# A change to a kernel

A Trainium2 kernel in Tile for eight cores. Each change is traced through the code before it is run; then its result is given, and at the end why.

## The inputs

From the reference program:

~~~python
D_MODEL = 1024
BATCH = 1
SEQ = 256
DEPTH = 1
CHUNK = 64
Q_BLOCK = 128
EPS = 1e-6
ROPE_THETA = 10000.0
DIFF_HEADS = 4
DIFF_HEAD_DIM = 64
DIFF_V_DIM = 2 * DIFF_HEAD_DIM
DIFF_WIDTH = DIFF_HEADS * 2 * DIFF_HEAD_DIM
CONV_WIDTH = 512
CONV_K = 3
N_MEM = 256
MEM_HEADS = 4
MEM_HEAD_DIM = 128
MEM_WIDTH = MEM_HEADS * MEM_HEAD_DIM
N_BRANCH = 3
BRANCH_WIDTH = 512
IN_SIZES = (DIFF_WIDTH, DIFF_WIDTH, DIFF_WIDTH,
            CONV_WIDTH, CONV_WIDTH, CONV_WIDTH,
            MEM_WIDTH, N_BRANCH * D_MODEL)
IN_TOTAL = sum(IN_SIZES)
N_EXPERTS = 32
TOP_K = 4
D_FF = D_MODEL
SWIGLU_LIMIT = 7.0
SWIGLU_ALPHA = 1.702
MOE_BLOCK = 256
kernel_name = "hybrid_diffattn_shortconv_memxattn_moe"
_drawn_inputs = setup_float32
def setup_float32(seed: int = 0) -> dict:
    key = jax.random.key(0)
    ks = jax.random.split(key, 26)
    f32 = jnp.float32
    L, D, E = DEPTH, D_MODEL, N_EXPERTS
    def nrm(k, shape, scale):
        return jax.random.normal(k, shape, f32) * scale
    def gain(k, shape):
        return 1.0 + 0.02 * jax.random.normal(k, shape, f32)
    return {
        "x": nrm(ks[0], (BATCH, SEQ, D), 1.0),
        "mem": nrm(ks[1], (BATCH, N_MEM, D), 1.0),
        "g_mix": gain(ks[2], (L, D)),
        "w_in": nrm(ks[3], (L, D, IN_TOTAL), D ** -0.5),
        "g_q_diff": gain(ks[4], (L, DIFF_HEAD_DIM)),
        "g_k_diff": gain(ks[5], (L, DIFF_HEAD_DIM)),
        "lambda_q1": nrm(ks[6], (L, DIFF_HEAD_DIM), 0.1),
        "lambda_k1": nrm(ks[7], (L, DIFF_HEAD_DIM), 0.1),
        "lambda_q2": nrm(ks[8], (L, DIFF_HEAD_DIM), 0.1),
        "lambda_k2": nrm(ks[9], (L, DIFF_HEAD_DIM), 0.1),
        "g_subln": gain(ks[10], (L, DIFF_V_DIM)),
        "conv_w": nrm(ks[11], (L, CONV_K, CONV_WIDTH), CONV_K ** -0.5),
        "g_mem": gain(ks[12], (L, D)),
        "w_mem_kv": nrm(ks[13], (L, D, 2 * MEM_WIDTH), D ** -0.5),
        "g_q_mem": gain(ks[14], (L, MEM_HEAD_DIM)),
        "g_k_mem": gain(ks[15], (L, MEM_HEAD_DIM)),
        "w_branch": nrm(ks[16], (L, N_BRANCH, BRANCH_WIDTH, D), BRANCH_WIDTH ** -0.5),
        "w_out": nrm(ks[17], (L, D, D), D ** -0.5),
        "g_ffn": gain(ks[18], (L, D)),
        "w_router": nrm(ks[19], (L, D, E), D ** -0.5),
        "b_router": nrm(ks[20], (L, E), 0.01),
        "w_gate_up": nrm(ks[21], (L, E, D, 2 * D_FF), D ** -0.5),
        "b_gate_up": nrm(ks[22], (L, E, 2 * D_FF), 0.02),
        "w_down": nrm(ks[23], (L, E, D_FF, D), D_FF ** -0.5),
        "b_down": nrm(ks[24], (L, E, D), 0.02),
    }
def setup_float32(seed=0):
    import zlib
    import numpy as np
    out = dict(_drawn_inputs(seed))
    spreads = {}
    factors = {'g_q_diff': 17.004,
     'g_k_diff': 11.87,
     'lambda_k2': 30.594,
     'g_mem': 5.829,
     'g_q_mem': 6.568,
     'g_k_mem': 8.0,
     'b_gate_up': 5.922,
     'b_down': 28.596,
     'lambda_q1': 64.0,
     'lambda_k1': 4.483,
     'g_subln': 8.0,
     'g_ffn': 3.321,
     'b_router': 7.161}
    for name, (base, spread) in spreads.items():
        noise = np.random.default_rng([zlib.crc32(name.encode()), seed]).standard_normal(out[name].shape)
        drawn = base * np.exp(spread * noise) if base else spread * noise
        out[name] = __import__('jax').numpy.asarray(drawn.astype(out[name].dtype))
    for name, factor in factors.items():
        out[name] = (out[name] * factor).astype(out[name].dtype)
    return out
def setup_inputs():
    return {k: jnp.asarray(v).astype(jnp.bfloat16) for k, v in setup_float32(0).items()}
~~~

## The kernel

This version passes the check below. Parts that the changes do not touch are left out, as marked.

~~~python
import numpy as np
import concourse.bass as bass
import concourse.tile as tile
from contextlib import ExitStack
from concourse import mybir
BF = mybir.dt.bfloat16
HF = mybir.dt.float16
F32 = mybir.dt.float32
U16 = mybir.dt.uint16
I32 = mybir.dt.int32
ACTF = mybir.ActivationFunctionType
OP = mybir.AluOpType
AX = mybir.AxisListType
ET = mybir.EngineType
ALL8 = ("core_a", "core_b", "hbm")
GROUPS = [list(range(8))]
EPS = 1e-6
CAP = 64
NBUF = 25
def input_shard_spec():
    return {
        "w_branch": (None, None, None, ALL8),
        "w_out": (None, ALL8, None),
        "w_gate_up": (None, ALL8, None, None),
        "b_gate_up": (None, ALL8, None),
        "w_down": (None, ALL8, None, None),
        "b_down": (None, ALL8, None),
    }
def _consts():
# ... lines 30 to 43 left out
    iota = np.tile(np.tile(np.arange(64), 2)[None, :], (128, 1))
# ... lines 45 to 58 left out
def kernel(tc, ins, outs):
    nc = tc.nc
    with tc.manual_schedule(engines={ET.SP}):
        _body(tc, nc, ins, outs[0])
def _body(tc, nc, ins, out):
# ... lines 64 to 74 left out
    V, G, S = nc.vector, nc.gpsimd, nc.scalar
    mmul = nc.tensor.matmul
    sync = nc.sync
    def T(pool, shape, dt, name):
        return pool.tile(shape, dt, name=name)
    def bc(ap, n):
        return ap.partition_broadcast(n)
    with ExitStack() as es:
# ... lines 83 to 110 left out
        S.dma_start(out=x_sb[0][:], in_=x[0:128, :])
# ... lines 112 to 126 left out
        def late_loads(arm):
            G.dma_start(out=cF[:], in_=cf_d[:])
            if arm == 1:
                for i, n in enumerate(["lambda_q1", "lambda_k1", "lambda_q2", "lambda_k2"]):
                    G.dma_start(out=lamv[:, i, :], in_=bc(ins[n][0], 128))
                G.dma_start(out=gsub[:], in_=bc(ins["g_subln"][0], 128))
            if arm == 0:
                G.dma_start(out=rowQ[0:1, :], in_=ins["g_q_mem"][:, :])
                G.dma_start(out=rowQ[1:2, :], in_=ins["g_k_mem"][:, :])
        def later_loads():
            G.dma_start(out=br[:], in_=bc(ins["b_router"][0], 64))
            G.dma_start(out=rowB[:], in_=ins["g_ffn"][0].rearrange("(k p) -> k p", p=128))
            G.dma_start(out=wr[:], in_=ins["w_router"][0].rearrange("(k p) e -> p k e", p=128))
            for m in range(2):
                G.dma_start(out=xown[m * 32:m * 32 + 16, :], in_=x[bass.ds(pid * 16 + m * 128, 16), :])
            G.dma_start(out=sel[:].rearrange("p m t -> p (m t)"), in_=sel_d[bass.ds(pid * 128, 128), :])
            G.dma_start(out=bgu[:], in_=ins["b_gate_up"][0])
            for h in range(2):
                G.dma_start(out=bd[64 * h:64 * h + 4, :], in_=ins["b_down"][0])
        with_cols = lambda t, c0, w: t[:, bass.ds(c0, w)].rearrange("(k p) n -> p k n", p=128)
        sync.dma_start(out=wo[:], in_=ins["w_out"][0])
        sync.dma_start(out=wg[:, :, 0, :], in_=with_cols(w_in, pid * 128 + 3584, 128))
        for arm in tc.Switch({ET.SP: role}, 3):
            if arm == 1:
                for s in (1, 0, 2):
                    sync.dma_start(out=seg[s][:, :, 0:128], in_=with_cols(w_in, (pid & 3) * 128 + 512 * s, 128))
            elif arm == 0:
                for m in range(2):
                    sync.dma_start(out=mem_sb[m][:], in_=mem[m * 128:(m + 1) * 128, :])
                sync.dma_start(out=seg[0][:], in_=with_cols(w_in, (pid & 1) * 256 + 3072, 256))
                sync.dma_start(out=seg[1][:], in_=with_cols(w_kv, (pid & 1) * 256, 256))
                sync.dma_start(out=seg[2][:], in_=with_cols(w_kv, (pid & 1) * 256 + 512, 256))
            else:
                for s in (2, 1, 0):
                    sync.dma_start(out=seg[s][:], in_=with_cols(w_in, (pid & 1) * 256 + 1536 + 512 * s, 256))
        for n in range(1, 3):
            sync.dma_start(out=wg[:, :, n, :], in_=with_cols(w_in, pid * 128 + (3584 + 1024 * n), 128))
        sync.dma_start(out=wb[:], in_=ins["w_branch"][0].rearrange("n (c p) d -> p n c d", p=128))
        order = [(e, c) for e in range(2) for c in range(12)]
        order += [(2, c) for c in range(8)] + [(3, c) for c in range(8)]
        order += [(2, c) for c in range(8, 12)] + [(3, c) for c in range(8, 12)]
        stream = []
        slots = {}
        wsrc = [wpool]
        limit = [33]
        def load_next(after=None):
            if len(slots) >= limit[0]:
                return
            e, c = order[len(slots)]
            t = wsrc[0].tile([128, 2048], BF, name="wc")
            if c < 8:
                dst, src = t[:], ins["w_gate_up"][0, e, c * 128:(c + 1) * 128, :]
            elif e < 3:
                k = 2 * (c - 8)
                dst = t[:].rearrange("p (k d) -> p k d", k=2)
                src = ins["w_down"][0, e, k * 128:(k + 2) * 128, :].rearrange("(k p) d -> p k d", p=128)
            else:
                q = c - 8
                dst = t[:].rearrange("p (k d) -> p k d", k=8)
                src = ins["w_down"][0, e, :, q * 256:(q + 1) * 256].rearrange("(k p) d -> p k d", p=128)
            d = sync.dma_start(out=dst, in_=src)
            if len(stream) >= 3:
                tc.add_manual_dep(d.ins, stream[-3].ins.name,
                                  mybir.DependencyInfo(mybir.DependencyClass.Sync, mybir.DependencyReason.DATA),
                                  reason="bounded prefetch")
            if after is not None:
                tc.add_manual_dep(d.ins, after.ins.name,
                                  mybir.DependencyInfo(mybir.DependencyClass.Sync, mybir.DependencyReason.DATA),
                                  reason="the exchange goes first")
            stream.append(d)
            slots[e, c] = dst
        def load_to(n, after=None):
            while len(slots) < n:
                load_next(after)
        def mark(i):
            fl = G.memset(flag[:, i:i + 1], 0.0)
            tc.keep_in_program_order(fl)
            return fl
        load_to(9)
        idB = cB[:, 0:128]
        upB = cB[:, 128:256]
        foldB = cB[:, 256:384].rearrange("p (m c) -> p m c", m=2)
        e64 = cB[0:64, 384:448]
        oneh = cB[0:4, 448:704]
        identF = cF[:, 0:128]
        iotaF = cF[:, 128:256]
        idH = T(sb, [128, 128], HF, "idH")
        oneB = T(sb, [128, 128], BF, "oneB")
        halfs = T(sb, [128, 8], F32, "halfs")
        V.memset(halfs[:], -0.5)
        V.memset(oneB[:], 1.0)
        def rsqrt(dst, src, n, tmp):
            V.tensor_scalar(tmp, src, 1.0 / n, EPS, OP.mult, OP.add)
            G.tensor_tensor(dst, tmp, halfs[0:dst.shape[0], 0:dst.shape[-1]], OP.pow)
        wrF = T(sb, [128, 8, 32], F32, "wrF")
        brF = T(sb, [64, 32], F32, "brF")
        colA = T(sb, [128, 8], F32, "colA")
        colB = T(sb, [128, 8], F32, "colB")
        hT = T(p1, [128, 8, 256], HF, "hT")
        th = T(p1, [128, 3, 256], HF, "th")
        ysend = T(p1, [128, 512], BF, "ysend")
        Y = T(p1, [128, 8, 512], BF, "Y")
        part = T(p1, [128, 2, 1024], BF, "part")
        V.memset(ysend[:], 0.0)
        def col_of(row, n, dst, ps):
            rT = ps.tile([128, 128], BF, name="rT")
            nc.tensor.transpose(rT[:, 0:n], row[0:n, :], idB[0:n, 0:n])
            V.tensor_copy(dst, rT[:, 0:dst.shape[-1]])
        def norm_squares(pool, src, ss, m, tag):
            jA = T(pool, [128, 512], BF, "jA%d" % m + tag)
            jV = T(pool, [128, 512], BF, "jV%d" % m + tag)
            S.activation(jA[:], src[m][:, 0:512], ACTF.Square, accum_out=ss[:, m, 0:1])
            V.scalar_tensor_tensor(jV[:], src[m][:, 512:1024], 1.0, src[m][:, 512:1024], OP.mult, OP.mult, accum_out=ss[:, m, 1:2])
        def norm_scale(pool, ss, tag):
            s1 = T(pool, [128, 2], F32, "s1" + tag)
            r = T(pool, [128, 2], F32, "r" + tag)
            V.tensor_tensor(s1[:], ss[:, :, 0], ss[:, :, 1], OP.add)
            rsqrt(r[:], s1[:], 1024, s1[:])
            return r
        def norm_diag(pool, r, tag):
            dg = T(pool, [128, 2, 2, 128], BF, "dg" + tag)
            for m in range(2):
                V.tensor_scalar(dg[:, m, 0, :], idB, r[:, m:m + 1], None, OP.mult)
                V.scalar_tensor_tensor(dg[:, m, 1, :], idB, r[:, m:m + 1], dg[:, m, 0, :], OP.mult, OP.subtract)
            return dg
        def norm_transpose(src, dg, gcol, dst, ps, ks=range(8), wu=None, wn=256):
            for k in ks:
                xt = ps.tile([128, 256], F32, name="xt")
                if wu is not None:
                    mmul(wu[:, 0:wn], lhsT=junk[:, 0:128], rhs=junk[:, 0:wn], start=True, stop=True)
                for m in range(2):
                    for h in range(2):
                        mmul(xt[:, m * 128:(m + 1) * 128], lhsT=src[m][:, k * 128:(k + 1) * 128], rhs=dg[:, m, h, :], start=h == 0, stop=h == 1)
                if k % 2 == 0:
                    S.mul(dst[:, k, :], xt[:], gcol[:, k:k + 1])
                else:
                    V.tensor_scalar(dst[:, k, :], xt[:], gcol[:, k:k + 1], None, OP.mult)
        def keep_warm(ps, n, name="wu"):
            wu = ps.tile([128, 512], F32, name=name)
            for _ in range(n):
                mmul(wu[:], lhsT=junk[:, 0:128], rhs=junk[:], start=True, stop=True)
        def gates(ps, names=("gp0", "gp1")):
            for n in range(3):
                gp = ps.tile([128, 256], F32, name=names[n % 2])
                for k in range(8):
                    mmul(gp[:], lhsT=wg[:, k, n, :], rhs=hT[:, k, :], start=k == 0, stop=k == 7)
                S.activation(th[:, n, :], gp[:], ACTF.Tanh, scale=0.5)
# ... lines 274 to 278 left out
        for arm in tc.Switch(dis, 3):
            with tc.sbuf_pool(name="ar%d" % arm, bufs=1) as ar:
                with tc.psum_pool(name="psa%d" % arm, bufs=1) as ps, tc.psum_pool(name="psx%d" % arm, bufs=4) as psx:
# ... lines 282 to 289 left out
                    wu = ps.tile([128, 512], F32, name="wu")
                    for _ in range(2 if arm == 1 else 6):
                        mmul(wu[:], lhsT=junk[:, 0:128], rhs=junk[:], start=True, stop=True)
                    col_of(rowA[:], 8, colA[:], ps)
# ... lines 294 to 297 left out
                    if arm == 0:
                        norm_squares(ar, mem_sb, ssm, 1, "m")
                        rm = norm_scale(ar, ssm, "m")
                    norm_transpose(x_sb, dgx, colA, hT, psx, range(0, 4), wu, 512 if arm == 0 else 256)
                    if arm == 0:
                        dgm = norm_diag(ar, rm, "m")
                    norm_transpose(x_sb, dgx, colA, hT, psx, range(4, 8), wu, 512 if arm == 0 else 256)
                    if arm != 1:
                        colR = T(ar, [128, 12], F32, "colR")
                        col_of((rowM if arm == 0 else rowC)[:], 16, colR[:], ps)
                memT_of = None
                if arm == 0:
# ... lines 310 to 313 left out
                elif arm == 0:
                    _memattn(tc, nc, ar, hT, memT, memT_of, seg, colR, identF, idB, idH, ysend, rsqrt, part, rowQ, idB, later_loads, gates)
                else:
                    _conv(tc, nc, ar, hT, seg, colR, pid, ysend)
                if arm == 2:
# ... lines 319 to 321 left out
        with tc.collective(replica_groups=GROUPS, shared_outs=[Y[:]], sems=1) as cc:
# ... lines 323 to 325 left out
            cc.wait_inc(s, inc, acquire=[Y[:]])
        load_to(14, sent)
        P2 = T(sb, [128, 2048], BF, "P2")
        mT = T(p1, [128, 256], BF, "mT")
        with tc.psum_pool(name="ps1", bufs=1) as ps:
# ... lines 331 to 333 left out
            cB_ps = ps.tile([128, 8], BF, name="cBp")
            nc.tensor.transpose(cB_ps[:], rowB[:], idB[0:8, 0:8])
            V.tensor_copy(colB[:], cB_ps[:])
            pr = []
            chunks = [[Y[:, h, 0:256] for h in (4, 5, 2, 3)],
                      [Y[:, 6 + h // 2, (h % 2) * 256:(h % 2) * 256 + 256] for h in range(4)],
                      [Y[:, h // 2, (h % 2) * 256:(h % 2) * 256 + 256] for h in range(4)]]
            for n in range(3):
                bo = ps.tile([128, 256], F32, name="bo%d" % n)
# ... lines 343 to 350 left out
        with tc.psum_pool(name="ps1b", bufs=1) as ps:
            for m in range(2):
                for hf in range(2):
                    wp = ps.tile([128, 512], F32, name="wp%d%d" % (m, hf))
                    mmul(wp[:], lhsT=mT[:, m * 128:(m + 1) * 128], rhs=wo[:, hf * 512:(hf + 1) * 512], start=True, stop=True)
                    dst = part[:, m, hf * 512:(hf + 1) * 512]
                    if hf == 0:
                        S.mul(dst, wp[:], 0.5)
                    else:
                        V.tensor_scalar(dst, wp[:], 0.5, None, OP.mult)
            keep_warm(ps, 16)
        with tc.collective(replica_groups=GROUPS, shared_outs=[P2[:]], sems=1) as cc:
# ... lines 363 to 366 left out
            cc.wait_inc(s, inc, acquire=[P2[:]])
        load_to(22, sent)
        p1s.close()
        p2 = es.enter_context(tc.sbuf_pool(name="p2", bufs=1))
# ... lines 371 to 373 left out
        HU = T(sb, [128, 2, 1024], U16, "HU")
        GU = T(sb, [128, 2, 64], U16, "GU")
        H = HU[:].bitcast(HF)
        x2s = T(p2, [128, 1024], BF, "x2s")
        psA = es.enter_context(tc.psum_pool(name="psA", bufs=1))
        acc = [[psA.tile([128, 512], F32, name="acc%d%d" % (m, hf)) for hf in range(2)] for m in range(2)]
        with tc.psum_pool(name="ps2", bufs=1) as ps, tc.sbuf_pool(name="own", bufs=1) as ow:
            xt = ps.tile([128, 8, 64], F32, name="x2T")
            xq = [ps.tile([64, 512], F32, name="xq%d" % hf) for hf in range(2)]
            lg = ps.tile([64, 32], F32, name="lg")
# ... lines 384 to 395 left out
            with tc.manual_schedule(engines={ET.PE, ET.Activation, ET.DVE}):
# ... lines 397 to 412 left out
                for k in range(0, 8, 4):
                    V.tensor_tensor(xg[:, k:k + 4, :], xt[:, k:k + 4, :], colB[:, k:k + 4].unsqueeze(2).broadcast_to([128, 4, 64]), OP.mult)
                for k in range(8):
                    mmul(lg[:], lhsT=xg[:, k, :], rhs=wrF[:, k, :], start=k == 0, stop=k == 7)
                for hf in range(2):
                    S.mul(send[:, hf * 512:(hf + 1) * 512], xq[hf][:], r[:])
                V.scalar_tensor_tensor(lgs[:], lg[:], r[:], brF[:], OP.mult, OP.add)
                V.max(top[:], lgs[:])
# ... lines 421 to 436 left out
        with tc.collective(replica_groups=GROUPS, shared_outs=[HU[:], GU[:]], sems=2) as cc:
# ... lines 438 to 443 left out
            for i, dst in enumerate((HU, GU)):
                cc.wait_inc(cc.sems[i], inc[i], acquire=[dst[:]])
        load_to(NBUF, sent)
        wpool2 = es.enter_context(tc.sbuf_pool(name="wp2", bufs=6))
        wsrc[0] = wpool2
        load_to(NBUF + 6, sent)
        wsrc[0] = wpool
        xgA = T(p2, [128, 8, CAP], HF, "xgA")
        xgB = T(p2, [128, 8, 3 * CAP], HF, "xgB")
        GT = T(p2, [128, 4, 2, 128], HF, "GT")
        gT4 = T(p2, [128, 2, 128], HF, "gT4")
        go = T(p2, [128, 2, 4], F32, "go")
        goW = T(p2, [128, 2, 128], HF, "goW")
        key = T(p2, [128, 2, 4], F32, "key")
        PA = T(p2, [128, 2, CAP], HF, "PA")
        PB = T(p2, [128, 2, 3, CAP], HF, "PB")
        Pg = T(p2, [128, 2, 4, 2 * CAP], HF, "Pg")
        mkB = T(p2, [128, 2, 4], BF, "mkB")
        full = T(p2, [128, 4], F32, "full")
        most = T(p2, [128, 1], F32, "most")
        over = T(p2, [128, 1], I32, "over")
        kb = T(p2, [128, 2, 3], F32, "kb")
        off = T(p2, [128, 2, 4], F32, "off")
        pieces = ((0, 768), (768, 256))
        po = [T(p2, [128, 2, n], BF, "po%d" % i) for i, (_, n) in enumerate(pieces)]
        P3 = [T(p2, [128, 2 * n], BF, "P3%d" % i) for i, (_, n) in enumerate(pieces)]
        fin = [T(p2, [64, n], BF, "fin%d" % i) for i, (_, n) in enumerate(pieces)]
        O = [T(p2, [128, 2, n], BF, "O%d" % i) for i, (_, n) in enumerate(pieces)]
        yb = [T(p2, [128, 256], BF, "yb%d" % q) for q in range(4)]
        G.memset(goW[:], 0.0)
        for q in range(4):
            G.memset(yb[q][:], 0.0)
        gall = GU[:].bitcast(F32)
        with tc.psum_pool(name="psE", bufs=1) as ps, tc.sbuf_pool(name="ex", bufs=2) as xp:
            V.tensor_copy(go[:], gall[:, :, bass.ds(pid * 4, 4)])
            V.tensor_scalar(mkB[:], go[:], 0.0, None, OP.is_gt)
            V.tensor_scalar(off[:], mkB[:], -1000.0, 1000.0, OP.mult, OP.add)
            pp = ps.tile([128, 3, 4], F32, name="py")
            mmul(pp[:, 0, :], lhsT=upB, rhs=mkB[:, 0, :], start=True, stop=True)
            mmul(pp[:, 1, :], lhsT=upB, rhs=mkB[:, 1, :], start=True, stop=False)
            mmul(pp[:, 1, :], lhsT=oneB[:], rhs=mkB[:, 0, :], start=False, stop=True)
            for m in range(2):
                mmul(pp[:, 2, :], lhsT=oneB[:], rhs=mkB[:, m, :], start=m == 0, stop=m == 1)
            keep_warm(ps, 2, "pg")
            V.tensor_tensor(key[:], pp[:, 0:2, :], off[:], OP.add)
            for m in range(2):
                V.tensor_scalar(PA[:, m, :], iotaF[:, 0:CAP], key[:, m, 0:1], None, OP.is_equal)
            V.tensor_scalar(full[:], pp[:, 2, :], float(CAP), 0.0, OP.is_gt, OP.add, accum_out=most[:])
            gx = [ps.tile([128, 4, CAP], F32, name=n) for n in ("gtp", "pu")]
            for k in range(8):
                for m in range(2):
                    mmul(gx[k // 4][:, k % 4, :], lhsT=H[:, m, k * 128:(k + 1) * 128], rhs=PA[:, m, :], start=k % 4 == 0 and m == 0, stop=m == 1,
                         skip_group_check=True)
            keep_warm(ps, 2, "pg")
            for i in range(2):
                V.tensor_tensor(xgA[:, 4 * i:4 * i + 4, :], gx[i][:], colB[:, 4 * i:4 * i + 4].unsqueeze(2).broadcast_to([128, 4, CAP]), OP.mult)
            for e in range(1, 4):
                for m in range(2):
                    V.tensor_scalar(PB[:, m, e - 1, :], iotaF[:, 0:CAP], key[:, m, e:e + 1], None, OP.is_equal)
            V.tensor_scalar(over[:], most[:], 1.0, None, OP.min)
            for h in range(2):
                G.tensor_copy(goW[:, :, 64 * h:64 * h + 4], go[:])
            for e in range(4):
                for m in range(2):
                    G.tensor_scalar(Pg[:, m, e, :], iotaF[:], key[:, m, e:e + 1], go[:, m, e:e + 1], OP.is_equal, OP.mult)
            acts = {}
            def gate_up_act(e):
                W = [slots[e, c] for c in range(8)]
                xe = (lambda k: xgA[:, k, :]) if e == 0 else (lambda k: xgB[:, k, (e - 1) * CAP:e * CAP])
                pg = ps.tile([128, 8, CAP], F32, name="pg")
                pu = [ps.tile([128, 4, CAP], F32, name=n) for n in ("pu", "gtp")]
                def bias(t, c0, n):
                    for f in range(n):
                        mmul(t[:, f, :], lhsT=bgu[:, c0 + f * 128:c0 + (f + 1) * 128], rhs=oneh[:, e * CAP:(e + 1) * CAP],
                             start=f == 0, stop=False, skip_group_check=True)
                def rows(t, c0, n, k):
                    for f in range(n):
                        mmul(t[:, f, :], lhsT=W[k][:, c0 + f * 128:c0 + (f + 1) * 128], rhs=xe(k), start=False, stop=k == 7,
                             skip_group_check=True)
                def part_of(t, c0, n, free=False):
                    bias(t, c0, n)
                    for k in range(8):
                        rows(t, c0, n, k)
                        if free:
                            load_next()
                parts = ((pg, 0, 8), (pu[0], 1024, 4), (pu[1], 1536, 4))
                if e == 0:
                    for t, c0, n in parts:
                        bias(t, c0, n)
                    for k in range(8):
                        for t, c0, n in parts:
                            rows(t, c0, n, k)
                        load_next()
                    gather_rest()
                else:
                    part_of(*parts[0])
                    part_of(*parts[1])
                gm = xp.tile([128, 8, CAP], HF, name="gm")
                um = xp.tile([128, 8, CAP], HF, name="um")
                tt = xp.tile([128, 8, CAP], HF, name="tt")
                t1 = xp.tile([128, 8, CAP], HF, name="t1")
                ac = acts[e] = xp.tile([128, 8, CAP], BF, name="ac")
                V.tensor_scalar(gm[:], pg[:], 7.0, None, OP.min)
                S.activation(tt[:], gm[:], ACTF.Tanh, scale=0.851)
                for i in range(2):
                    if i == 1 and e:
                        part_of(*parts[2], True)
                    fs = slice(4 * i, 4 * i + 4)
                    V.tensor_scalar(um[:, fs, :], pu[i][:], 7.0, -7.0, OP.min, OP.max)
                    V.scalar_tensor_tensor(t1[:, fs, :], um[:, fs, :], 1.0, gm[:, fs, :], OP.add, OP.mult)
                    V.scalar_tensor_tensor(ac[:, fs, :], tt[:, fs, :], 1.0, t1[:, fs, :], OP.add, OP.mult)
            def gather_rest():
                for kk in range(4):
                    gx = ps.tile([128, 2, 3 * CAP], F32, name=("gtp", "py")[kk % 2])
                    for k in range(2):
                        for m in range(2):
                            mmul(gx[:, k, :], lhsT=H[:, m, (kk * 2 + k) * 128:(kk * 2 + k + 1) * 128],
                                 rhs=PB[:, m, :, :].rearrange("p e c -> p (e c)"), start=m == 0, stop=m == 1)
                    S.mul(xgB[:, kk * 2, :], gx[:, 0, :], colB[:, kk * 2:kk * 2 + 1])
                    V.tensor_scalar(xgB[:, kk * 2 + 1, :], gx[:, 1, :], colB[:, kk * 2 + 1:kk * 2 + 2], None, OP.mult)
            def combine_tables():
                gtp = ps.tile([128, 4, 2, 128], HF, name="gtp")
                for e in range(4):
                    for m in range(2):
                        nc.tensor.transpose(gtp[:, e, m, :], Pg[:, m, e, :], idH[:])
                S.copy(GT[:], gtp[:])
                g4p = ps.tile([128, 2, 128], HF, name="py")
                for m in range(2):
                    nc.tensor.transpose(g4p[:, m, :], goW[:, m, :], idH[:])
                S.copy(gT4[:], g4p[:])
                for m in range(2):
                    for hf in range(2):
                        mmul(acc[m][hf][:], lhsT=gT4[64 * hf:64 * hf + 4, m, :], rhs=bd[64 * hf:64 * hf + 4, hf * 512:(hf + 1) * 512],
                             start=False, stop=False, skip_group_check=True)
            def down_combine(e):
                py = ps.tile([128, 512], F32, name="py")
                for f in range(8):
                    for hf in range(2):
                        mmul(py[hf * 64:(hf + 1) * 64, :], lhsT=acts[e][:, f, :], rhs=slots[e, 8 + f // 2][:, f % 2, hf * 512:(hf + 1) * 512],
                             start=f == 0, stop=f == 7, skip_group_check=True)
                    if f % 2:
                        load_next()
                ye = xp.tile([128, 512], BF, name="ye")
                S.mul(ye[:], py[:], 0.5)
                for m in range(2):
                    for hf in range(2):
                        mmul(acc[m][hf][:], lhsT=GT[hf * 64:(hf + 1) * 64, e, m, :], rhs=ye[hf * 64:(hf + 1) * 64, :],
                             start=False, stop=False, skip_group_check=True)
            gate_up_act(0)
            combine_tables()
            down_combine(0)
            gate_up_act(1)
            down_combine(1)
            gate_up_act(2)
            four = (ET.PE, ET.Activation, ET.DVE, ET.Pool)
            beyond = nc.values_load(over[0:1, 0:1], engines=four, min_val=0, max_val=1)
            scr = [wpool.tile([128, 2048], BF, name="wc") for _ in range(5)]
            sps = [ps.tile([128, 512], F32, name=n) for n in ("pg", "pu", "py")]
            sgt = ps.tile([128, 4, 128], HF, name="gtp")
            def overflow():
                REST = 192
                wX = [scr[0][:, h * 1024:(h + 1) * 1024].rearrange("p (k f) -> p k f", k=8) for h in range(2)]
                wD = scr[1][:].rearrange("p (k d) -> p k d", k=2)
                xs = scr[2][:, 0:1536].bitcast(HF).rearrange("p (k c) -> p k c", k=8)
                ax = scr[3][:, 0:1536].rearrange("p (f c) -> p f c", f=8)
                yx = [scr[3][:, 1536:2048], scr[2][:, 1536:2048]]
                PS = scr[4][:, 0:384].bitcast(HF).rearrange("p (m c) -> p m c", m=2)
                PGS = scr[4][:, 384:768].bitcast(HF).rearrange("p (m c) -> p m c", m=2)
                GTS = scr[4][:, 768:1280].bitcast(HF).rearrange("p (s m t) -> p s m t", s=2, m=2)
                gm, um, tt, t1 = [scr[4][:, 1280 + i * REST:1280 + (i + 1) * REST].bitcast(HF) for i in range(4)]
                chunks = ((0, 128), (128, 64))
                for e in range(4):
                    for b in range(3):
                        V.tensor_scalar(kb[:, :, b], key[:, :, e], -float(CAP + 64 * b), None, OP.add)
                    for m in range(2):
                        for b in range(3):
                            V.tensor_scalar(PS[:, m, b * 64:(b + 1) * 64], iotaF[:, 0:64], kb[:, m, b:b + 1], None, OP.is_equal)
                        V.tensor_scalar(PGS[:, m, :], PS[:, m, :], go[:, m, e:e + 1], None, OP.mult)
                    for k in range(8):
                        gx = sps[1][:, 0:REST]
                        for m in range(2):
                            mmul(gx, lhsT=H[:, m, k * 128:(k + 1) * 128], rhs=PS[:, m, :], start=m == 0, stop=m == 1)
                        V.tensor_scalar(xs[:, k, :], gx, colB[:, k:k + 1], None, OP.mult)
                    for c, (c0, n) in enumerate(chunks):
                        for m in range(2):
                            nc.tensor.transpose(sgt[0:n, 2 * c + m, :], PGS[:, m, c0:c0 + n], idH[:])
                            V.tensor_copy(GTS[0:n, c, m, :], sgt[0:n, 2 * c + m, :])
                    for f in range(8):
                        for h in range(2):
                            c0 = h * 1024 + f * 128
                            G.dma_start(out=wX[h], in_=ins["w_gate_up"][0, e, :, c0:c0 + 128].rearrange("(k p) f -> p k f", p=128))
                            t = sps[0][:, h * REST:(h + 1) * REST]
                            for b in range(3):
                                mmul(t[:, b * 64:(b + 1) * 64], lhsT=bgu[:, c0:c0 + 128], rhs=oneh[:, e * 64:(e + 1) * 64],
                                     start=h == 0 and b == 0, stop=False, skip_group_check=True)
                            for k in range(8):
                                mmul(t, lhsT=wX[h][:, k, :], rhs=xs[:, k, :], start=False, stop=k == 7, skip_group_check=True)
                        V.tensor_scalar(gm, sps[0][:, 0:REST], 7.0, None, OP.min)
                        S.activation(tt, gm, ACTF.Tanh, scale=0.851)
                        V.tensor_scalar(um, sps[0][:, REST:2 * REST], 7.0, -7.0, OP.min, OP.max)
                        V.scalar_tensor_tensor(t1, um, 1.0, gm, OP.add, OP.mult)
                        V.scalar_tensor_tensor(ax[:, f, :], tt, 1.0, t1, OP.add, OP.mult)
                    for c, (c0, n) in enumerate(chunks):
                        for fp in range(4):
                            G.dma_start(out=wD, in_=ins["w_down"][0, e, fp * 256:(fp + 1) * 256, :].rearrange("(k p) d -> p k d", p=128))
                            for j in range(2):
                                f = 2 * fp + j
                                for hf in range(2):
                                    mmul(sps[1 + hf][0:n, :], lhsT=ax[:, f, c0:c0 + n], rhs=wD[:, j, hf * 512:(hf + 1) * 512],
                                         start=f == 0, stop=f == 7, skip_group_check=True)
                        for hf in range(2):
                            S.mul(yx[hf][0:n, :], sps[1 + hf][0:n, :], 0.5)
                        for m in range(2):
                            for hf in range(2):
                                mmul(acc[m][hf][:], lhsT=GTS[0:n, c, m, :], rhs=yx[hf][0:n, :], start=False, stop=False, skip_group_check=True)
            for arm in tc.Switch({t: beyond for t in four}, 2):
                if arm == 1:
                    overflow()
            limit[0] = 48
            load_to(48)
            gate_up_act(3)
            down_combine(2)
            e, ac = 3, acts[3]
            with tc.manual_schedule(engines={ET.PE, ET.Activation, ET.DVE, ET.SP}):
                with tc.collective(replica_groups=GROUPS, shared_outs=[P3[0][:], P3[1][:], O[0][:], O[1][:]], sems=4) as cc:
                    inc = [0] * 4
                    pys = {}
                    def down(q):
                        py = pys[q] = ps.tile([128, 128], F32, name=("py", "pu", "pg", "py")[q])
                        for f in range(8):
                            for h in range(2):
                                mmul(py[h * 64:(h + 1) * 64, :], lhsT=ac[:, f, :], rhs=slots[e, 8 + q][:, f, h * 128:(h + 1) * 128],
                                     start=f == 0, stop=f == 7, skip_group_check=True)
                        S.mul(yb[q][0:64, 0:128], py[0:64, :], 0.5)
                        V.tensor_scalar(yb[q][64:128, 128:256], py[64:128, :], 0.5, None, OP.mult)
                    def combine(q):
                        hf, c1 = q // 2, (q % 2) * 256
                        for m in range(2):
                            mmul(acc[m][hf][:, c1:c1 + 256], lhsT=GT[:, e, m, :], rhs=yb[q][:], start=False, stop=True, skip_group_check=True)
                    def warm(n):
                        wu = ps.tile([128, 512], F32, name="gtp")
                        for _ in range(n):
                            mmul(wu[:], lhsT=junk[:, 0:128], rhs=junk[:], start=True, stop=True)
                    def leave(q):
                        hf, c1 = q // 2, (q % 2) * 256
                        i, c2 = (0, q * 256) if q < 3 else (1, 0)
                        S.copy(po[i][:, 0, c2:c2 + 256], acc[0][hf][:, c1:c1 + 256])
                        V.tensor_copy(po[i][:, 1, c2:c2 + 256], acc[1][hf][:, c1:c1 + 256])
                        if q >= 2:
                            inc[i] = cc.remote_dma_broadcast_einops(P3[i][:], po[i][:].rearrange("p m d -> p (m d)"), remote_sem=cc.sems[i],
                                                                    rearrange="R (S p) f -> S (R p) f")
                    down(0)
                    warm(1)
                    down(1)
                    combine(0)
                    warm(1)
                    down(2)
                    leave(0)
                    combine(1)
                    leave(1)
                    combine(2)
                    leave(2)
                    warm(1)
                    down(3)
                    combine(3)
                    leave(3)
                    warm(2)
                    for i, (c0, n) in enumerate(pieces):
                        cc.wait_inc(cc.sems[i], inc[i], acquire=[P3[i][:]])
                        for c in range(0, n, 512):
                            w = min(512, n - c)
                            fq = ps.tile([64, w], F32, name=("gtp", "pu", "pg")[2 * i + (c > 0)])
                            for m in range(2):
                                mmul(fq[:], lhsT=foldB[:, m, :], rhs=P3[i][:, m * n + c:m * n + c + w], start=m == 0, stop=m == 1)
                            if i == 0:
                                (S.copy if c == 0 else V.tensor_copy)(fin[i][:, c:c + w], fq[:])
                            else:
                                S.copy(fin[i][:, 0:128], fq[:, 0:128])
                                V.tensor_copy(fin[i][:, 128:256], fq[:, 128:256])
                        for m in range(2):
                            inc[2 + i] += cc.remote_dma_broadcast_einops(O[i][:, m, :], fin[i][m * 32:m * 32 + 16, :],
                                                                         remote_sem=cc.sems[2 + i], repeat="R p f -> S (R p) f")
                    for i in range(2):
                        cc.wait_inc(cc.sems[2 + i], inc[2 + i], acquire=[O[i][:]])
                for i, (c0, n) in enumerate(pieces):
                    sync.dma_start(out=out[0].rearrange("(m p) d -> p m d", p=128)[:, :, c0:c0 + n], in_=O[i][:])
def _diff(tc, nc, ar, hT, seg, gqk, gsub, lamv, cs, identF, idB, ysend, rsqrt, later_loads, gates):
    V, G, S = nc.vector, nc.gpsimd, nc.scalar
    mmul = nc.tensor.matmul
    def T(shape, dt, name):
        return ar.tile(shape, dt, name=name)
# ... lines 735 to 749 left out
    with tc.psum_pool(name="pd", bufs=1) as ps:
        pq = [ps.tile([128, 3, 128], F32, name="pq%d" % m) for m in range(2)]
# ... lines 752 to 755 left out
        def rope(m):
            for s in range(2):
                pv = pq[m][:, s, :].rearrange("p (c d) -> p c d", c=2)
                V.tensor_tensor(tA[:, m, s], pv, ca[:, m, s, :].unsqueeze(1).broadcast_to([128, 2, 64]), OP.mult)
                for hh in range(2):
                    V.tensor_tensor(tB[:, m, s, :, hh * 32:hh * 32 + 32], pv[:, :, 32 - hh * 32:64 - hh * 32],
                                    sa[:, m, s, hh * 32:hh * 32 + 32].unsqueeze(1).broadcast_to([128, 2, 32]), OP.mult)
            V.tensor_tensor(fl(tA, m), fl(tA, m), fl(tB, m), OP.add)
        def squares(m):
            V.reduce_sum(st[:, m, :], sqt[:, m], axis=AX.X)
            rsqrt(rs[:, m, :], st[:, m, :], 64, st[:, m, :])
        def scaled(m):
            V.tensor_tensor(fl(tA, m), fl(tA, m), rs[:, m, :].unsqueeze(2).broadcast_to([128, 4, 64]), OP.mult)
            pt = ps.tile([128, 2, 128], F32, name="pt%d" % m)
            for s in range(2):
                nc.tensor.transpose(pt[:, s, :], tA[:, m, s].rearrange("p c d -> p (c d)"), identF)
            S.copy(qT[:, :, m, :], pt[:])
# ... lines 773 to 786 left out
    with tc.psum_pool(name="pd2", bufs=1) as ps:
# ... lines 788 to 793 left out
        scb = [ps.tile([128, 2, 512], F32, name="sc%d" % m) for m in range(2)]
# ... lines 795 to 815 left out
        for m in range(2):
# ... lines 817 to 822 left out
            pa[m] = ps.tile([128, 2, 128], BF, name="pa%d" % m)
# ... lines 824 to 826 left out
        for m in range(2):
            S.copy(aT[:, m:2 * m + 1, :], pa[m][:, 0:m + 1, :])
            po[m] = ps.tile([128, 128], F32, name="po%d" % m)
# ... lines 830 to 835 left out
        py = ps.tile([128, 256], BF, name="pa0")
        for m in range(2):
            V.scalar_tensor_tensor(y[:, m, :], po[m][:], ro[:, m:m + 1], gs[:], OP.mult, OP.mult)
            nc.tensor.transpose(py[:, m * 128:(m + 1) * 128], y[:, m, :], idB)
        S.copy(ysend[:, 0:256], py[:])
def _memattn(tc, nc, ar, hT, memT, memT_of, seg, colR, identF, idB, idH, ysend, rsqrt, part, rowQ, idB_, later_loads, gates):
    V, G, S = nc.vector, nc.gpsimd, nc.scalar
    mmul = nc.tensor.matmul
    def T(shape, dt, name):
        return ar.tile(shape, dt, name=name)
# ... lines 846 to 849 left out
    with tc.psum_pool(name="pm", bufs=1) as ps:
        pp = [ps.tile([128, 2, 2, 128], F32, name="mp%d" % i) for i in range(2)]
        pv = ps.tile([128, 2, 256], F32, name="mpv")
        def project(i, t, sg):
            for m in range(2):
                for k in range(8):
                    mmul(pp[i][:, m].rearrange("p a d -> p (a d)"), lhsT=t[:, k, m * 128:(m + 1) * 128], rhs=seg[sg][:, k, :], start=k == 0, stop=k == 7)
        st = T([128, 2, 2, 2], F32, "mst")
        rs = T([128, 2, 2, 2], F32, "mrs")
        def squares(i):
            sq = part[:, i, :].bitcast(F32)
            S.activation(sq, pp[i][:].rearrange("p m a d -> p (m a d)"), ACTF.Square)
            V.reduce_sum(st[:, i].rearrange("p m a -> p (m a)"), sq.rearrange("p (m d) -> p m d", m=4), axis=AX.X)
            rsqrt(rs[:, i].rearrange("p m a -> p (m a)"), st[:, i].rearrange("p m a -> p (m a)"), 128, st[:, i].rearrange("p m a -> p (m a)"))
        def scaled(i):
# ... lines 865 to 867 left out
            for m in range(2):
                pt = ps.tile([128, 2, 128], F32, name="mpt%d" % m)
# ... lines 870 to 872 left out
                if i == 1:
                    S.mul(dst, pt[:], gc[:])
                else:
                    S.copy(dst, pt[:])
        project(0, hT, 0)
# ... lines 878 to 883 left out
        gqk_t = ps.tile([128, 16], BF, name="mpt0")
# ... lines 885 to 895 left out
    with tc.psum_pool(name="pm2", bufs=1) as ps:
# ... lines 897 to 899 left out
        for j in range(2):
            sc = scs[j] = ps.tile([128, 2, 256], F32, name="msc%d" % j)
# ... lines 902 to 908 left out
        for j in range(2):
            V.reciprocal(sm[:, j, :], sm[:, j, :])
            pTT = pTTs[j] = ps.tile([128, 2, 2, 128], HF, name="pTT%d" % j)
# ... lines 912 to 917 left out
        for j in range(2):
            pT = T([128, 2, 256], HF, "mpT%d" % j)
            S.copy(pT[:].rearrange("p k q -> p (k q)"), pTTs[j][:].rearrange("p k m q -> p (k m q)"))
            po = ps.tile([128, 256], F32, name="mpo%d" % j)
# ... lines 922 to 925 left out
def _conv(tc, nc, ar, hT, seg, colp, pid, ysend):
    V, G, S = nc.vector, nc.gpsimd, nc.scalar
    mmul = nc.tensor.matmul
    cw = ar.tile([128, 3, 2], F32, name="cw")
    for k in range(3):
        V.tensor_copy(cw[:, k, :], colp[:, bass.ds((pid & 1) * 2 + 4 * k, 2)])
    u = ar.tile([128, 2, 258], F32, name="u")
    V.memset(u[:, :, 0:2], 0.0)
    chs = ar.tile([128, 2, 256], F32, name="chs")
    t = ar.tile([128, 2, 256], F32, name="ct")
    with tc.psum_pool(name="pc", bufs=1) as ps:
        pc = [ps.tile([128, 2, 256], F32, name="pc%d" % s) for s in range(3)]
# ... lines 938 to 951 left out
~~~

## The check

Each version is built for the chip and then run in the instruction-level simulator with its race detector on. The run must end, and the outputs must be finite and agree with the reference within bounds. A version can fail by a data race, a semaphore race, a deadlock, NaN or inf, wrong values, a read of memory that it has not written, or a refusal by the build. The simulator fills memory that was never written with NaN and refuses most reads of bytes that still belong to an earlier tile. Tile gives a tile its slot at its first write; tiles of one tag take their slots in the order in which the code first writes them, while other ready work may be reordered; a deadlock over slots is found when the kernel is built.

## Change 1, to the kernel above

~~~diff
--- before.py
+++ after.py
@@ -202,7 +202,7 @@
             fl = G.memset(flag[:, i:i + 1], 0.0)
             tc.keep_in_program_order(fl)
             return fl
-        load_to(9)
+        load_to(10)
         idB = cB[:, 0:128]
         upB = cB[:, 128:256]
         foldB = cB[:, 256:384].rearrange("p (m c) -> p m c", m=2)
@@ -511,7 +511,7 @@
                 W = [slots[e, c] for c in range(8)]
                 xe = (lambda k: xgA[:, k, :]) if e == 0 else (lambda k: xgB[:, k, (e - 1) * CAP:e * CAP])
                 pg = ps.tile([128, 8, CAP], F32, name="pg")
-                pu = [ps.tile([128, 4, CAP], F32, name=n) for n in ("pu", "gtp")]
+                pu = [ps.tile([128, 4, CAP], F32, name=n) for n in ("pu", "gtp" if e else "py")]
                 def bias(t, c0, n):
                     for f in range(n):
                         mmul(t[:, f, :], lhsT=bgu[:, c0 + f * 128:c0 + (f + 1) * 128], rhs=oneh[:, e * CAP:(e + 1) * CAP],
@@ -534,7 +534,6 @@
                         for t, c0, n in parts:
                             rows(t, c0, n, k)
                         load_next()
-                    gather_rest()
                 else:
                     part_of(*parts[0])
                     part_of(*parts[1])
@@ -545,6 +544,8 @@
                 ac = acts[e] = xp.tile([128, 8, CAP], BF, name="ac")
                 V.tensor_scalar(gm[:], pg[:], 7.0, None, OP.min)
                 S.activation(tt[:], gm[:], ACTF.Tanh, scale=0.851)
+                if e == 0:
+                    gather_rest()
                 for i in range(2):
                     if i == 1 and e:
                         part_of(*parts[2], True)
@@ -554,20 +555,20 @@
                     V.scalar_tensor_tensor(ac[:, fs, :], tt[:, fs, :], 1.0, t1[:, fs, :], OP.add, OP.mult)
             def gather_rest():
                 for kk in range(4):
-                    gx = ps.tile([128, 2, 3 * CAP], F32, name=("gtp", "py")[kk % 2])
+                    gx = ps.tile([128, 2, 3 * CAP], F32, name=("gtp", "pg")[kk % 2])
                     for k in range(2):
                         for m in range(2):
                             mmul(gx[:, k, :], lhsT=H[:, m, (kk * 2 + k) * 128:(kk * 2 + k + 1) * 128],
                                  rhs=PB[:, m, :, :].rearrange("p e c -> p (e c)"), start=m == 0, stop=m == 1)
                     S.mul(xgB[:, kk * 2, :], gx[:, 0, :], colB[:, kk * 2:kk * 2 + 1])
-                    V.tensor_scalar(xgB[:, kk * 2 + 1, :], gx[:, 1, :], colB[:, kk * 2 + 1:kk * 2 + 2], None, OP.mult)
+                    S.mul(xgB[:, kk * 2 + 1, :], gx[:, 1, :], colB[:, kk * 2 + 1:kk * 2 + 2])
             def combine_tables():
                 gtp = ps.tile([128, 4, 2, 128], HF, name="gtp")
                 for e in range(4):
                     for m in range(2):
                         nc.tensor.transpose(gtp[:, e, m, :], Pg[:, m, e, :], idH[:])
                 S.copy(GT[:], gtp[:])
-                g4p = ps.tile([128, 2, 128], HF, name="py")
+                g4p = ps.tile([128, 2, 128], HF, name="pu")
                 for m in range(2):
                     nc.tensor.transpose(g4p[:, m, :], goW[:, m, :], idH[:])
                 S.copy(gT4[:], g4p[:])
@@ -594,7 +595,6 @@
             down_combine(0)
             gate_up_act(1)
             down_combine(1)
-            gate_up_act(2)
             four = (ET.PE, ET.Activation, ET.DVE, ET.Pool)
             beyond = nc.values_load(over[0:1, 0:1], engines=four, min_val=0, max_val=1)
             scr = [wpool.tile([128, 2048], BF, name="wc") for _ in range(5)]
@@ -659,6 +659,7 @@
             for arm in tc.Switch({t: beyond for t in four}, 2):
                 if arm == 1:
                     overflow()
+                gate_up_act(2)
             limit[0] = 48
             load_to(48)
             gate_up_act(3)
~~~

### Trace

1. The diff, hunk by hunk.
 - `load_to(9)` becomes `load_to(10)`: one more `wc` tile is loaded early on the SP queue.
 - In `gate_up_act`, the second `pu` tile of expert 0 moves from PSUM tag `gtp` to `py`.
 - `gather_rest()` moves from before `gm` to after the Tanh, still for `e == 0` only.
 - `gather_rest` uses tags `gtp`/`pg` in place of `gtp`/`py`, and its odd `xgB` rows are scaled by ScalarE rather than VectorE.
 - `g4p` moves from `py` to `pu`.
 - The call `gate_up_act(2)` after `down_combine(1)` is removed.
 - `gate_up_act(2)` is added in the body of `for arm in tc.Switch(...)`, level with `if arm == 1:`, so it touches `pg`, `pu`, `gtp`, the five `xp` tags and `acts[2]` once per arm.

2. Extra early load. Can it want a slot that is not free? `NBUF = 25` and index 9 is the tenth `wc` tile, (0, 9). `load_to(14, sent)` then issues 4 loads instead of 5. The dependency on `stream[-3]` names load 6, which is already issued. Nothing after counts loads other than through `len(slots)`, so the totals 14, 22, 25 and 31 stay. This place is sound.

3. Expert 0's PSUM tags. The pool has `bufs=1` and tags `py`, `pg`, `gtp`, `pu`, which with the four `acc` tiles makes 8 banks.
 - `pp` (`py`) is last read by the `key` and `full` instructions, both ahead of expert 0's bias matmuls into the new `py` tile.
 - That tile is [128, 4, 64] fp32, 1024 bytes, within one bank. Its `start` is on f = 0 only, so bits are cleared once; later columns find clear bits and overwrite, then accumulate. The Trainium skill's PSUM page describes exactly that use of `first_mm`.

4. The moved gather. Does it wait on a bank that only later code frees? At that point `pu` and `py` hold unread halves of expert 0.
 - kk = 0 takes `gtp`, whose earlier holder `gx[0]` was read by the `xgA` multiply.
 - kk = 1 takes `pg`, whose holder was read by `V.tensor_scalar(gm[:], pg[:], ...)`, already written above.
 - kk = 2 takes `gtp` after the two `S.mul` of kk = 0; kk = 3 takes `pg` after those of kk = 1.
 None needs `pu` or `py`, so no cycle forms. Each tile is 2 × 192 × 4 = 1536 bytes. The k = 1 group starts only after the k = 0 group has stopped, so its clearing of bits harms no open sum.

5. Scaling on ScalarE: `S.mul` reads PSUM and writes fp16 SBUF with a per-partition column `colB`, the same form as the even row. ScalarE may read PSUM. `xgB` has all 8 k rows written before expert 1 reads it, as kk runs 0 to 3 and rows are 2kk and 2kk + 1.

6. `g4p` on `pu`: [128, 2, 128] fp16 is 512 bytes. It follows `um`'s read of `pu[0]` for i = 0. `down_combine(0)`'s `py` follows `um`'s read of `pu[1]`. Expert 1's `pu` waits for `S.copy(gT4[:], g4p[:])`, which depends on nothing later. The chain is acyclic.

7. Loads inside the moved call. Does tracing `gate_up_act(2)` twice issue DMAs twice? After `load_to(31)` the limit is 33. Expert 0's eight `load_next()` calls bring indices 31 and 32, and the rest return. Inside the Switch, `len(slots)` is 33, so all 16 calls return. SP, which is not among `four`, gets no instruction in the arms. Expert 2's weights are indices 24 to 31, all loaded. The later 15 loads need slots up to index 21's, freed by `down_combine(1)`.

8. PSUM in the arms. Arm 0 writes new `pg`, `pu`, `gtp`. Arm 1 writes `sps` and `sgt` in `overflow`, then its own expert 2 tiles. Every `sps` tile is last read within `overflow` before the next holder, so bank reuse inside arm 1 has a finite order.

9. Results leaving the arms. Which tile does `down_combine(2)` read? The Switch loop traces arm 0, then arm 1. Both run `ac = acts[e] = xp.tile([128, 8, CAP], BF, name="ac")` with e = 2.
 - First trip, arm 0: `acts[2]` is a tile, here A, written by the two final `scalar_tensor_tensor` instructions.
 - Last trip, arm 1: `acts[2]` is rebound to a second tile B, written by that arm's own instructions only.
 - After the Switch, `down_combine(2)` runs `mmul(py[...], lhsT=acts[e][:, f, :], ...)` and so reads B, whichever arm ran.
 A has no reader at all.

10. Could A and B be one storage by construction? They are separate `tile()` results under tag `ac` in a pool with `bufs=2`, and each gets its slot at its own first write. Before the Switch, `acts[0]` and `acts[1]` occupied both slots, and both were released by `down_combine(0)` and `down_combine(1)`. A takes one slot and B takes one afterwards. In rotation, A takes the slot of `acts[0]` and B that of `acts[1]`. Even if B lands on A's slot, B's first write is in arm 1 and is not executed when arm 0 runs, so the bytes belong to A or to `acts[1]`.

11. Does arm 0 actually run? `beyond` is min(`most`, 1), and `most` counts the core's experts with more than 64 tokens. The mean load is 256 × 4 / 32 = 32 tokens per expert, so a count above 64 on every one of eight cores is implausible. At least one core takes arm 0. There `down_combine(2)` reads a tile that no executed instruction has written, holding an earlier tile's bytes.

12. Weighing. The left-out lines do not bear on this. Steps 2 to 8 close. Steps 9 to 11 give a fault on any core without overflow. The simulator refuses bytes that still belong to an earlier tile; were the refusal to miss it, expert 2's contribution would use expert 1's activations and the values would be wrong. The way out is an allocator that treats the arms' tiles as one, which nothing printed shows. The forecast is a refused read of another tile's data, with wrong values as second choice.

Verdict before the run: it reads memory that it has not written, or goes out of bounds (chance of passing: 14 in 100).

### Result

The version read memory that it had not written, or went out of bounds.

~~~text
concourse.bass_interp.WorkerFailure: Worker process crashed during simulation: 1 (exit code 1), 2 (exit code 1), 3 (exit code 1), 4 (exit code 1), 5 (exit code 1), 6 (exit code 1), 7 (exit code 1), 8 (exit code 1)
Worker 1 raised RuntimeError: Attempt to read data for sbuf tensor ac_3505 (id: 242) accessed memory that's potentially conflicting with
- ac_2037 (line 544, id: 237)
(The other workers' errors are in this exception's `raised`, and on stderr.)
~~~

## Trying a fix

Step 9 found it: `ac_3505` (id 242) is arm 1's `acts[2]`, read by `down_combine(2)` though only arm 0 ran. `ac_2037` (id 237, line 544) is an earlier `ac` holding those bytes. The repair tried here is one unconditional producer; tracing the call once after the Switch supplies it.

~~~diff
--- before.py
+++ after.py
@@ -660,5 +660,5 @@
                 if arm == 1:
                     overflow()
-                gate_up_act(2)
+            gate_up_act(2)
             limit[0] = 48
             load_to(48)
~~~

`acts[2]` becomes one tile, written on every path before `down_combine(2)` reads it. The call still follows the Switch's loads and precedes `limit[0] = 48`, so it issues no load. Expert 2 and 3 take the two `ac` slots of experts 0 and 1. The 47 `wpool` tiles, if the pool has 25 slots, need 22 releases, all available from experts 0 and 1. A race after the old stopping point could still show, but the printed PSUM order looks sound. Chance of passing: 90 in 100.

The patched version passed the check.

By the code a single `gate_up_act(2)` after the Switch gives `down_combine(2)` a tile written on either path, and the run passed on the arms that its cores took; the patched version was not run on a chip. The patch cures the fault and adds no guard. It gives up the placing of expert 2's gate and up work inside the arms. The code shows no second tile of this kind to mend. No run tested the other hunks one by one.

## Why change 1 failed

The deciding rule comes from the code: a Python name rebound in each arm keeps the last traced arm's tile, while a core executes one arm only. The refusal of another tile's bytes comes from the simulator. Before the change, `gate_up_act(2)` stood ahead of the Switch, so its one tile was written unconditionally.

Harm on a chip is not shown. The ids in the message are five apart, and one call of `gate_up_act` makes five SBUF tiles, of which `ac` is the last. Between `acts[1]` and arm 1's tile the code makes more than five, so `ac_2037` is, by inference, arm 0's `acts[2]`, and the two arms' tiles share bytes in this build. A chip that took arm 0 would then find arm 0's activations there, which are the values wanted. The code is still at fault, since nothing in it makes the two tiles share a slot: with another placement, `down_combine(2)` would read whatever the slot holds. The patch removes that dependence on the placement.

The trace in hindsight. The forecast was right. Steps 9 and 11 decided it: the first gave the tile that is read after the join, the second a core that takes arm 0.

Step 10's slot rotation was a guess, and it was wrong if, as the ids indicate, `ac_2037` is arm 0's tile: B then lies on A's bytes and not on those of `acts[1]`. On the same reading step 12's fallback was wrong too, as a missed refusal would have given expert 2's own activations and not expert 1's. Step 11 estimated the routing counts rather than computing them; the failure of all eight workers fits it, though only worker 1's error is printed. The patched version keeps the new tags, the moved gather and the tenth early load, and it passed, which bears out the conclusions of steps 2 to 6. It calls `gate_up_act(2)` once after the join, so it does not test the per-arm tracing of steps 7 and 8.

To carry over. When a call that allocates a tile moves into the body of a `tc.Switch` loop, check that what is read after the join is one tile, either allocated before the Switch and written in every arm or written once outside the arms.
